# A change to a kernel

A Trainium2 kernel in Tile for eight cores. Each change is traced through the code before it is run; then its result is given, and at the end why.

## The inputs

From the reference program:

~~~python
D_MODEL = 1024
BATCH = 1
SEQ = 512
DEPTH = 2
GRID_W = 64
NORM_EPS = 1e-6
NA_HEADS = 8
NA_HEAD_DIM = 64
NA_WIDTH = NA_HEADS * NA_HEAD_DIM
NA_KH_MAX = 8
NA_KW = 16
SSD_D_INNER = D_MODEL
SSD_HEAD_DIM = 64
SSD_HEADS = SSD_D_INNER // SSD_HEAD_DIM
SSD_GROUPS = 4
SSD_STATE = 128
SSD_CONV = 4
SSD_CHUNK = 128
SSD_CONV_DIM = SSD_D_INNER + 2 * SSD_GROUPS * SSD_STATE
DT_MIN = 0.001
DT_MAX = 0.1
EVEN_SPLITS = [NA_WIDTH, 2 * NA_WIDTH, 3 * NA_WIDTH,
               3 * NA_WIDTH + SSD_D_INNER,
               3 * NA_WIDTH + SSD_D_INNER + SSD_CONV_DIM]
EVEN_IN_WIDTH = 3 * NA_WIDTH + SSD_D_INNER + SSD_CONV_DIM + 2 * SSD_HEADS
EVEN_MIX_WIDTH = NA_WIDTH + SSD_D_INNER
GQA_HEADS = 16
GQA_KV_HEADS = 4
GQA_HEAD_DIM = 64
GQA_Q_WIDTH = GQA_HEADS * GQA_HEAD_DIM
GQA_KV_WIDTH = GQA_KV_HEADS * GQA_HEAD_DIM
ODD_IN_WIDTH = GQA_Q_WIDTH + 2 * GQA_KV_WIDTH
ROPE_THETA = 10000.0
Q_BLOCK = 128
FFN_HIDDEN = -(-8 * D_MODEL // (3 * 256)) * 256
N_ODD = DEPTH // 2
~~~

The reference program's inputs, by name, type and shape, before any split over the cores:

~~~text
x: bfloat16 [1, 512, 1024]
even_mix_norm: bfloat16 [1, 1024]
even_w_in: bfloat16 [1, 1024, 4640]
na_q_norm: bfloat16 [1, 64]
na_k_norm: bfloat16 [1, 64]
na_rel_bias: bfloat16 [1, 8, 15, 31]
ssd_conv_w: bfloat16 [1, 4, 2048]
ssd_conv_b: bfloat16 [1, 2048]
ssd_dt_bias: bfloat16 [1, 2, 16]
ssd_A_log: bfloat16 [1, 2, 16]
ssd_D: bfloat16 [1, 16]
ssd_out_norm: bfloat16 [1, 1024]
even_w_out: bfloat16 [1, 1536, 1024]
odd_mix_norm: bfloat16 [1, 1024]
odd_w_qkv: bfloat16 [1, 1024, 1536]
gqa_q_norm: bfloat16 [1, 64]
gqa_k_norm: bfloat16 [1, 64]
odd_w_out: bfloat16 [1, 1024, 1024]
ffn_norm: bfloat16 [2, 1024]
ffn_w13: bfloat16 [2, 1024, 5632]
ffn_w2: bfloat16 [2, 2816, 1024]
~~~

## The kernel

This version passes the check below. Parts that the changes do not touch are left out, as marked.

~~~python
from contextlib import ExitStack
import ml_dtypes
import numpy as np
import concourse.bass as bass
from concourse import mybir
F32 = mybir.dt.float32
F16 = mybir.dt.float16
BF = mybir.dt.bfloat16
ACT = mybir.ActivationFunctionType
ALU = mybir.AluOpType
AX = mybir.AxisListType
NEG = -1.0e30
EPS = 1e-6
S = 512
D = 1024
HID = 2816
HC = HID // 8
HF = 256
GROUP = [list(range(8))]
def input_shard_spec():
    return {}
def _consts():
# ... lines 23 to 33 left out
    wm = np.where(win, 0.0, NEG)
# ... lines 35 to 39 left out
    packb = np.concatenate([ident, blk[:, 0:128:64], wm, sel.reshape(128, 1024), np.tile(mf, (1, 2)), np.tile(mb, (1, 2))],
# ... lines 41 to 48 left out
    cosT = np.cos(ang)[:, d // 2].T
    sinT = np.sin(ang)[:, d // 2].T * np.where(d % 2 == 0, -1.0, 1.0)[:, None]
    rope = np.concatenate([cosT, sinT], axis=1).astype(np.float32)
    r = np.arange(8)
    pair = (r[:, None] // 2 == r[None, :] // 2).astype(np.float32)
    return packb, packf, rope, pair
def kernel(tc, ins, outs):
# ... lines 56 to 62 left out
    toep_d = nc.dram_tensor("toep_scratch", [128, 728], BF)
    pid = nc.partition_id()
    g2 = pid // 2
    es = ExitStack()
    W = es.enter_context(tc.sbuf_pool(name="w", bufs=1))
    A = es.enter_context(tc.sbuf_pool(name="a", bufs=1))
    T = es.enter_context(tc.sbuf_pool(name="t", bufs=3))
    PS = es.enter_context(tc.psum_pool(name="ps", bufs=4))
    def mm(shape, dt=F32):
        return PS.tile(shape, dt, name="mm", tag="mm", bufs=4)
    def tp(shape, dt=F32):
        return PS.tile(shape, dt, name="tp", tag="tp", bufs=2)
    def acc(shape, dt=F32):
        return PS.tile(shape, dt, name="acc", tag="acc", bufs=2)
    def ft(name, shape=(128, S)):
        return T.tile(list(shape), F32, name=name, tag="f", bufs=6)
    def ht(name, shape=(128, S), dt=F16):
        return T.tile(list(shape), dt, name=name, tag="h", bufs=8)
    ld = nc.sync.dma_start
    V = nc.vector
# ... lines 83 to 88 stand in the diff
    packf = A.tile([128, 384], F32, name="packf")
    gmix = A.tile([128, 8], BF, name="gmix")
    C.dma_start(out=packb[:, 0:194], in_=packb_d[:, 0:194])
    C.dma_start(out=gmix[:], in_=ins["even_mix_norm"][0].rearrange("(k p) -> p k", p=128))
    for t in range(4):
        ld(out=x_sb[:, t, :], in_=x_v[:, t, :])
    w_in = ins["even_w_in"][0].rearrange("(ko p) n -> p ko n", p=128)
    w_dt = W.tile([128, 8, 18], BF, name="w_dt")
    w_xs = W.tile([128, 8, 128], BF, name="w_xs")
    w_bc = W.tile([128, 8, 2, 128], BF, name="w_bc")
    w_qkv0 = W.tile([128, 8, 3, 64], BF, name="w_qkv0")
    w_z = W.tile([128, 8, 128], BF, name="w_z")
    dtb = A.tile([128, 2, 2], BF, name="dtb")
    alog = A.tile([128, 2, 2], BF, name="alog")
    for j in range(2):
        ld(out=w_qkv0[:, :, j], in_=w_in[:, :, bass.ds(pid * 64 + 512 * j, 64)])
    ld(out=w_dt[:], in_=w_in[:, :, bass.ds(pid * 2 + 4608, 18)])
    ld(out=packf[:], in_=packf_d[:, :])
    ld(out=dtb[:], in_=ins["ssd_dt_bias"][0][:, bass.ds(pid * 2, 2)].unsqueeze(0).to_broadcast([128, 2, 2]))
    ld(out=alog[:], in_=ins["ssd_A_log"][0][:, bass.ds(pid * 2, 2)].unsqueeze(0).to_broadcast([128, 2, 2]))
    ld(out=w_bc[:, :, 0], in_=w_in[:, :, bass.ds(g2 * 128 + 3584, 128)])
    NC, NR = 16, 8
    R_CB, R_QK = 12, 15
    R_ON, R_F, R_OM, R_GQ, R_GK = 0, 1, 3, 4, 5
    crow = A.tile([NC, 128], BF, name="crow")
    rows = A.tile([NR, 128], BF, name="rows")
    P.memset(rows[:], 0.0)
    cw = ins["ssd_conv_w"][0]
    cb = ins["ssd_conv_b"]
    coffs = [pid * 128, g2 * 128 + 1024, g2 * 128 + 1536]
    ld(out=crow[R_QK:R_QK + 1, 0:64], in_=ins["na_q_norm"][:, :])
    ld(out=crow[R_QK:R_QK + 1, 64:128], in_=ins["na_k_norm"][:, :])
    ld(out=w_bc[:, :, 1], in_=w_in[:, :, bass.ds(g2 * 128 + 4096, 128)])
# ... lines 122 to 127 stand in the diff
    ld(out=packb[:, 194:1730], in_=packb_d[:, 194:1730])
    dsk = A.tile([128, 2], BF, name="dsk")
    pairm = A.tile([128, 8], F32, name="pairm")
    ld(out=dsk[:], in_=ins["ssd_D"][:, bass.ds(pid * 2, 2)].to_broadcast([128, 2]))
    ld(out=rows[R_ON:R_ON + 1, :], in_=ins["ssd_out_norm"][:, bass.ds(pid * 128, 128)])
    ld(out=rows[R_F:R_F + 2, :], in_=ins["ffn_norm"][:, bass.ds(pid * 128, 128)])
    ld(out=rows[R_OM:R_OM + 1, :], in_=ins["odd_mix_norm"][:, bass.ds(pid * 128, 128)])
    for j in range(2):
        ld(out=rows[R_GQ:R_GQ + 1, 64 * j:64 * j + 64], in_=ins["gqa_q_norm"][:, :])
        ld(out=rows[R_GK:R_GK + 1, 64 * j:64 * j + 64], in_=ins["gqa_k_norm"][:, :])
# ... lines 138 to 155 stand in the diff
    oc = bass.ds(pid * 128, 128)
    ld(out=w_os[:], in_=w_out[512:1536, oc].rearrange("(r p) n -> p r n", p=128))
    ld(out=w_on[:], in_=w_out[0:512, oc].rearrange("(r p) n -> p r n", p=64))
    w13, w2a, w2b = [], [], []
    w_qkv = W.tile([128, 8, 320], BF, name="w_qkv")
    w_oo = W.tile([128, 8, 128], BF, name="w_oo")
    rope = A.tile([128, 2, S], F32, name="rope")
    def load_ffn(l):
        w = W.tile([128, 8, 2 * HC], BF, name=f"w13_{l}")
        v = ins["ffn_w13"][l].rearrange("(ko p) n -> p ko n", p=128)
        ld(out=w[:, :, 0:HC], in_=v[:, :, bass.ds(pid * HC, HC)])
        ld(out=w[:, :, HC:2 * HC], in_=v[:, :, bass.ds(pid * HC + HID, HC)])
        w13.append(w)
        a = W.tile([128, 8, 2, 128], BF, name=f"w2a_{l}")
        b = W.tile([96, 8, 128], BF, name=f"w2b_{l}")
        v = ins["ffn_w2"][l][:, oc].rearrange("(r e) n -> e r n", e=HC)
        for j in range(2):
            ld(out=a[:, :, j], in_=v[128 * j:128 * j + 128])
        ld(out=b[:], in_=v[256:352])
        w2a.append(a)
        w2b.append(b)
    load_ffn(0)
    v = ins["odd_w_qkv"][0].rearrange("(ko p) n -> p ko n", p=128)
    ld(out=w_qkv[:, :, 0:128], in_=v[:, :, bass.ds(pid * 128, 128)])
    ld(out=w_qkv[:, :, 128:192], in_=v[:, :, bass.ds(g2 * 64 + 1024, 64)])
    ld(out=w_qkv[:, :, 192:256], in_=v[:, :, bass.ds(g2 * 64 + 1024, 64)])
    ld(out=w_qkv[:, :, 256:320], in_=v[:, :, bass.ds(g2 * 64 + 1280, 64)])
    ld(out=rope[:].rearrange("p a b -> p (a b)"), in_=rope_d[:, :])
    ld(out=w_oo[:], in_=ins["odd_w_out"][0][:, oc].rearrange("(r p) n -> p r n", p=128))
    load_ffn(1)
    identb = packb[:, 0:128]
    blk2 = packb[:, 128:130]
    wm = packb[:, 130:194]
    sel = packb[0:64, 194:1218].rearrange("p (b h l) -> p b h l", b=2, h=4)
    mask2 = packb[:, 1218:1730]
    identf = packf[:, 0:128]
    tri = packf[:, 128:256]
    swapf = packf[:, 256:384]
    identh = A.tile([128, 128], F16, name="identh")
    onesf = A.tile([128, 128], F32, name="onesf")
    onesb = A.tile([128, 1], BF, name="onesb")
    mhalf = A.tile([128, 8], F32, name="mhalf")
    GG = A.tile([128, 4, 64], BF, name="GG")
    P.memset(onesf[:], 1.0)
# ... lines 200 to 202 left out
    P.tensor_copy(identh[:], identb)
    def rsqrt(dst, src):
        P.tensor_tensor(out=dst, in0=src, in1=mhalf[:, 0:src.shape[1]], op=ALU.pow)
    def bcast_row(dst, col, t, start=True, stop=True):
        mmul(dst[:, t * 128:(t + 1) * 128], lhsT=col.to_broadcast([128, 128]), rhs=identf,
             start=start, stop=stop, skip_group_check=True)
    def proj(dst, lhs, rhs):
        for k in range(8):
            mmul(dst, lhsT=lhs(k), rhs=rhs(k), start=k == 0, stop=k == 7)
    ssq = A.tile([128, 4], F32, name="ssq0")
    xT = A.tile([128, 8, S], F16, name="xT", tag="x8c")
    for t in range(4):
        pt = mm([128, 8, 128], BF)
        for k in range(8):
            nc.tensor.transpose(pt[:, k], x_sb[:, t, k * 128:(k + 1) * 128], identb)
        junk = T.tile([128, D], BF, name="junk", tag="junk", bufs=1)
        C.activation(junk[:], x_sb[:, t], ACT.Square, accum_out=ssq[:, t:t + 1])
        V.tensor_tensor(out=xT[:, :, t * 128:(t + 1) * 128], in0=pt[:],
                        in1=gmix[:].unsqueeze(2).to_broadcast([128, 8, 128]), op=ALU.mult)
    ms0 = A.tile([128, 4], F32, name="ms0")
    rs0 = A.tile([128, 4], F32, name="rs0")
    V.tensor_scalar(ms0[:], ssq[:], 1.0 / D, EPS, ALU.mult, ALU.add)
    rsqrt(rs0[:], ms0[:])
    xk = lambda k: xT[:, k]
    qk_p = mm([128, S])
    proj(qk_p[:], lambda k: w_qkv0[:, k, 0:2].rearrange("p a b -> p (a b)"), xk)
    sq = ht("sq", dt=BF)
    C.activation(sq[:], qk_p[:], ACT.Square)
    qk_s = ft("qk_s")
    C.copy(qk_s[:], qk_p[:])
    dp = tp([128, 4, 2, 18])
    for t in range(4):
        for k in range(8):
            mmul(dp[:, t, 0], lhsT=xT[:, k, t * 128:(t + 1) * 128], rhs=w_dt[:, k], start=k == 0, stop=k == 7)
    dtr = A.tile([128, 4, 4], F32, name="dtr")
    for t in range(2):
        V.tensor_tensor(out=dtr[:, :, 2 * t:2 * t + 2], in0=dp[:, :, 0, 16 * t:16 * t + 2],
                        in1=rs0[:].unsqueeze(2).to_broadcast([128, 4, 2]), op=ALU.mult)
    n2p = tp([128, 4, 2])
    for t in range(4):
        mmul(n2p[:, t], lhsT=sq[:, t * 128:(t + 1) * 128], rhs=blk2, start=True, stop=True)
    ec0 = A.tile([128, 4], F32, name="ec0")
    V.tensor_scalar_mul(ec0[:], ms0[:], 64 * EPS)
    n2 = A.tile([128, 4, 2], F32, name="n2")
# ... lines 247 to 252 stand in the diff
    rb0 = A.tile([128, S], F32, name="rb0")
    C.copy(rb0[:], rbp[:])
    b4 = lambda ap: ap.rearrange("p a b -> p (a b)").unsqueeze(1).to_broadcast([128, 4, 4])
    V.tensor_tensor(out=dtr[:], in0=dtr[:], in1=b4(dtb[:]), op=ALU.add)
    ax = A.tile([128, 4, 4], F32, name="ax")
    nA = A.tile([128, 2, 2], F32, name="nA")
    dt = A.tile([128, 4, 4], F32, name="dt")
    lnd = A.tile([128, 4, 4], F32, name="lnd")
    av = A.tile([128, 4, 4], F32, name="av")
    V.scalar_tensor_tensor(ax[:], dtr[:], -1.0, dtr[:], ALU.mult, ALU.min)
    C.activation(nA[:], alog[:], ACT.Exp)
    C.activation(ax[:], ax[:], ACT.Exp)
    C.activation(ax[:], ax[:], ACT.Ln, bias=1.0)
# ... lines 266 to 286 stand in the diff
    q16 = A.tile([64, S], F16, name="q16")
# ... lines 288 to 295 stand in the diff
            if i < n:
                sc[i] = scores(i)
        def b(i):
            if i < n:
                mx = T.tile([128, 1], F32, name="mx", tag="mx", bufs=4)
                V.tensor_reduce(mx[:], sc[i][:], AX.X, ALU.max, negate=True)
                sm = T.tile([128, 1], F32, name="sm", tag="sm", bufs=4)
                p = ht("pr")
                if scale is None:
                    C.activation(p[:], sc[i][:], ACT.Exp, bias=mx[:], accum_out=sm[:])
                else:
                    V.tensor_tensor(out=mx[:], in0=mx[:], in1=scale(i), op=ALU.mult)
                    C.activation(p[:], sc[i][:], ACT.Exp, bias=mx[:], scale=scale(i), accum_out=sm[:])
                pr[i], st[i] = p, sm
        def c(i):
            if i < n:
                V.reciprocal(st[i][:], st[i][:])
                V.tensor_scalar_mul(pr[i][:], pr[i][:], st[i][:])
        def d(i):
            if i < n:
                pt_[i] = tp([128, 4, 128], F16)
                for k in range(4):
# ... lines 318 to 324 stand in the diff
            a(0)
            a(1)
            b(0)
            a(2)
            b(1)
            c(0)
            d(0)
        def step(i):
# ... lines 333 to 340 stand in the diff
        vp = tp([128, 4, 64])
        for t in range(4):
            for k in range(8):
                mmul(vp[:, t], lhsT=xT[:, k, t * 128:(t + 1) * 128], rhs=w_qkv0[:, k, 2], start=k == 0, stop=k == 7)
        V.tensor_tensor(out=v_sb[:], in0=vp[:], in1=rs0[:].unsqueeze(2).to_broadcast([128, 4, 64]), op=ALU.mult)
    def na_scores(t):
        s = mm([128, S])
        ts = slice(t * 128, (t + 1) * 128)
        mmul(s[:], lhsT=identb, rhs=tt[:, 7 - 2 * t:15 - 2 * t, :], start=True, stop=False)
        mmul(s[:], lhsT=q16[:, ts], rhs=k16[:], start=False, stop=True)
        return s
    hs = [slice(0, HF), slice(HF, S)]
    wj = [lambda k: w_bc[:, k, 0], lambda k: w_bc[:, k, 1], lambda k: w_xs[:, k]]
    order = [1, 2, 0]
    act, xp = {}, {}
    def silu_from(dst, half_x, eng):
        th = ft("th")
        C.activation(th[:], half_x, ACT.Tanh)
        eng.scalar_tensor_tensor(dst, th[:], 1.0, half_x, ALU.add, ALU.mult)
    def inproj(j):
        p = mm([128, S])
        proj(p[:], wj[order.index(j)], xk)
        e = A.tile([128, S + 4], F16, name=f"xp{j}")
        P.memset(e[:, 0:2], 0.0)
        P.memset(e[:, S + 2:S + 4], 0.0)
        V.tensor_tensor(out=e[:, 2:S + 2], in0=p[:], in1=rb0[:], op=ALU.mult)
        xp[j] = e
    def conv(j):
        p = mm([128, S])
        for k in range(4):
            mmul(p[:], lhsT=diag[:, 4 * j + k], rhs=xp[j][:, k:k + S], start=k == 0, stop=k == 3)
        hx = ft("hx")
        C.activation(hx[:], p[:], ACT.Identity, scale=0.5, bias=cbh[:, j:j + 1])
        a = A.tile([128, S], F16, name=f"xbc{j}")
        silu_from(a[:], hx[:], V)
        act[j] = a
    zs = A.tile([128, S], F16, name="zs")
    def zproj():
        z_p = mm([128, S])
        proj(z_p[:], lambda k: w_z[:, k], xk)
        hz = ft("hz")
        V.scalar_tensor_tensor(hz[:], z_p[:], 0.5, rb0[:], ALU.mult, ALU.mult)
# ... lines 383 to 419 left out
    def ssd(h, hf):
        Ef = A.tile([128, 4096], F16, name="ha", tag=f"ha{h}")
        E = Ef[:, hf * 1024:hf * 1024 + 1024]
        Em = E[:, 0:1024].rearrange("p (i l) -> p i l", i=4)
        sl = hs[hf]
        bc = mm([128, 2, HF])
        for dr in range(2):
            mmul(bc[:, dr], lhsT=sel[:, 0, dr * 2 + h], rhs=GTf[:, sl], start=True, stop=True)
        bd = mm([128, 2, HF])
        mmul(bd[:], lhsT=identb, rhs=mask2, start=True, stop=False, skip_group_check=True)
        for dr in range(2):
            mmul(bd[:, dr], lhsT=sel[:, 0, dr * 2 + h], rhs=GTf[:, sl], start=False, stop=False, skip_group_check=True)
        for dr in range(2):
            for t in range(2):
                mmul(bd[:, dr, t * 128:(t + 1) * 128], lhsT=GT[:, 2 * hf + t], rhs=sel[:, 1, dr * 2 + h], start=False,
                     stop=dr == 1 and t == 1, skip_group_check=True)
        o = hf * HF
        for i in range(4):
            for dr in range(2):
                hd = dr * 2 + h
                lo, hi = ((i + 1) * 128, S) if dr == 0 else (0, i * 128)
                lo, hi = max(lo, o), min(hi, o + HF)
                if hi > lo:
                    C.activation(Em[:, i, lo - o:hi - o], bc[:, dr, lo - o:hi - o], ACT.Exp, bias=GB[:, i, 1, hd:hd + 1])
        de = ht("de", (128, 2, HF))
        C.activation(de[:], bd[:], ACT.Exp)
        for t in range(2):
            V.tensor_tensor(out=Em[:, 2 * hf + t, t * 128:(t + 1) * 128], in0=de[:, 0, t * 128:(t + 1) * 128],
                            in1=de[:, 1, t * 128:(t + 1) * 128], op=ALU.add)
        V.tensor_tensor(out=Em[:], in0=Em[:], in1=CB[:, :, sl], op=ALU.mult)
        if h == 0:
            yps[hf] = acc([128, HF])
        for i in range(4):
            mmul(yps[hf][64 * h:64 * h + 64, :], lhsT=xtok[:, i, 64 * h:64 * h + 64], rhs=Em[:, i],
                 start=i == 0, stop=i == 3)
    def token_ssq(src, name, n):
        sq = ht("sq", (128, n * 128), BF)
        C.activation(sq[:], src, ACT.Square)
        p = tp([128, n])
        for t in range(n):
            mmul(p[:, t:t + 1], lhsT=sq[:, t * 128:(t + 1) * 128], rhs=onesb[:], start=True, stop=True)
        c = A.tile([128, n], F32, name=name)
        V.tensor_copy(c[:], p[:])
        return c
    ygs, ysas = {}, {}
    def ygate(hf):
        yg = A.tile([128, HF], F32, name=f"yg{hf}")
        V.scalar_tensor_tensor(yg[:], act[0][:, hs[hf]], dcol[:], yps[hf][:], ALU.mult, ALU.add)
        V.tensor_tensor(out=yg[:], in0=yg[:], in1=zs[:, hs[hf]], op=ALU.mult)
        ys = token_ssq(yg[:], f"ys{hf}", 2)
        ysa = A.tile([128, 8, 2], F32, name=f"ysa{hf}")
        with tc.collective(replica_groups=GROUP, shared_outs=[ysa[:]], sems=1, stream=f"s{hf}") as cc:
            cc.remote_dma_broadcast_einops(ysa[:], ys[:], remote_sem=cc.sems[0], repeat="R p f -> S p R f")
            cc.wait_inc(cc.sems[0], 16, acquire=[ysa[:]])
        ygs[hf], ysas[hf] = yg, ysa
    dcol = A.tile([128, 1], F32, name="dcol")
    xres = A.tile([128, S], F32, name="xres0")
    xres_g = A.tile([128, S], F32, name="xres_g")
    csw = A.tile([128, NR], F32, name="csw")
    def misc():
        pr_ = tp([128, NR], BF)
        nc.tensor.transpose(pr_[:], rows[:], identb[0:NR, 0:NR])
        V.tensor_copy(cols[:, NC:NC + NR], pr_[:])
        ps_ = tp([128, NR])
        mmul(ps_[:], lhsT=swapf, rhs=cols[:, NC:NC + NR], start=True, stop=True)
        V.tensor_copy(csw[:], ps_[:])
        V.tensor_copy(dcol[0:64], dsk[0:64, 0:1])
        V.tensor_copy(dcol[64:128], dsk[64:128, 1:2])
        xo_p = tp([128, 4, 128], BF)
# ... lines 489 to 495 stand in the diff
    na = attention(4, na_scores, v_sb, lambda t: o_p[:, t * 128:(t + 1) * 128])
    o_alls = {}
    def na_out():
        o_sb = A.tile([64, S], F16, name="o_sb")
        C.copy(o_sb[:], o_p[:])
        for hf in range(2):
            o_all = A.tile([64, 8, HF], F16, name="o_all", tag=f"oa{hf}")
            with tc.collective(replica_groups=GROUP, shared_outs=[o_all[:]], sems=1, stream=f"s{hf}") as cc:
                cc.remote_dma_broadcast_einops(o_all[:], o_sb[:, hs[hf]], remote_sem=cc.sems[0], repeat="R p f -> S p R f")
                cc.wait_inc(cc.sems[0], 16, acquire=[o_all[:]])
            o_alls[hf] = o_all
    inproj(1)
    inproj(2)
    na_v()
    na[0]()
    conv(1)
    conv(2)
    na[1]()
    inproj(0)
    decay()
    na[2]()
    cbmat(0, 2)
    conv(0)
    na[3]()
    cbmat(2, 4)
    na[4]()
    na_out()
    xtoks()
    ssd(0, 0)
# ... lines 525 to 610 stand in the diff
        with tc.collective(replica_groups=GROUP, shared_outs=[h_all[:]], sems=1, stream=f"s{hf}") as cc:
# ... lines 612 to 683 stand in the diff
        d = slice(64 * h, 64 * h + 64)
        s = mm([128, S])
        mmul(s[:], lhsT=q1[d, t * 128:(t + 1) * 128], rhs=k1[d], start=True, stop=True)
        return s
    steps = attention(8, gqa_scores, v1, lambda i: og[i // 4][64 * (i % 2):64 * (i % 2) + 64, (i // 2 % 2) * 128:(i // 2 % 2) * 128 + 128],
                      scale=lambda i: rqk[:, i // 2, i % 2:i % 2 + 1])
# ... lines 690 to 725 stand in the diff
            ts = slice(t * 128, (t + 1) * 128)
            for j in range(3):
                for r in range(8):
                    lhs = ha[:, j, r, ts] if j < 2 else hb[:, r, ts]
                    rhs = w2a[1][:, r, j] if j < 2 else w2b[1][:, r]
                    mmul(p[:, t], lhsT=lhs, rhs=rhs, start=j == 0 and r == 0, stop=j == 2 and r == 7)
            fo = A.tile([128, 128], BF, name=f"fo{hf}{t}")
            V.tensor_tensor(out=fo[:], in0=p[:, t], in1=x3t[hf][:, t], op=ALU.add)
            with tc.collective(replica_groups=GROUP, shared_outs=[fa[:, t]], sems=1, stream=f"s{t}") as cc:
# ... lines 735 to 738 stand in the diff
~~~

## The check

Each version is built for the chip and then run in the instruction-level simulator with its race detector on. The run must end, and the outputs must be finite and agree with the reference within bounds. A version can fail by a data race, a semaphore race, a deadlock, NaN or inf, wrong values, a read of memory that it has not written, or a refusal by the build. The simulator fills memory that was never written with NaN and refuses most reads of bytes that still belong to an earlier tile. Tile gives a tile its slot at its first write; tiles of one tag take their slots in the order in which the code first writes them, while other ready work may be reordered; a deadlock over slots is found when the kernel is built. The race detector takes semaphore waits and drains, with what follows from them, as order. Queue order serves between TensorE's matmuls and transposes, except in the row-tile case below; on another engine it does not order a compute instruction's write after an earlier compute instruction's read, whatever the distance. It also counts as data races, when nothing orders them, two engines on one PSUM bank and 32-partition quadrant, reads included; two matmuls from different row tiles of one tiling mode into one bank and quadrant; and two Pool instructions in which different Q7 cores both read or both write the same 16 partitions, the cores being counted from each operand's start partition. A wait on an engine's compute instruction covers its earlier compute instructions. Most reads of SBUF or PSUM bytes last written under another tensor's name are refused, padding included.

## Change 1, to the kernel above

~~~diff
--- before.py
+++ after.py
@@ -83,6 +83,16 @@
     C = nc.scalar
     P = nc.gpsimd
     mmul = nc.tensor.matmul
+    zt = A.tile([128, 728], BF, name="zt")
+    P.memset(zt[:], 0.0)
+    P.dma_start(out=toep_d[:, :], in_=zt[:])
+    flat = toep_d[:, :].flatten()[0:15 * 64 * 97]
+    tw = flat.rearrange("(y c w) -> y c w", c=64, w=97)[:, :, 0:31]
+    tr = flat.rearrange("(y e) -> y e", y=15)[:, 0:64 * 96].rearrange("y (c w) -> c y w", w=96)[:, :, 15:79]
+    rpb = ins["na_rel_bias"][0, bass.ds(pid, 1)]
+    P.dma_start(out=tw, in_=rpb[0].unsqueeze(1).to_broadcast([15, 64, 31]))
+    traw = A.tile([128, 16, 64], BF, name="traw")
+    P.memset(traw[:], 0.0)
     x_sb = A.tile([128, 4, D], BF, name="x_sb", tag="x8b")
     x_v = ins["x"][0].rearrange("(t p) d -> p t d", p=128)
     packb = A.tile([128, 1730], BF, name="packb")
@@ -122,6 +132,8 @@
     for j in range(3):
         ld(out=crow[4 * j:4 * j + 4, :], in_=cw[:, bass.ds(coffs[j], 128)])
         ld(out=crow[R_CB + j:R_CB + j + 1, :], in_=cb[:, bass.ds(coffs[j], 128)])
+    ld(out=traw[0:64, 0:15, :], in_=tr)
+    ld(out=traw[64:128, 1:16, :], in_=tr)
     ld(out=w_qkv0[:, :, 2], in_=w_in[:, :, bass.ds(pid * 64 + 1024, 64)])
     ld(out=w_xs[:], in_=w_in[:, :, bass.ds(pid * 128 + 2560, 128)])
     ld(out=w_z[:], in_=w_in[:, :, bass.ds(pid * 128 + 1536, 128)])
@@ -138,18 +150,6 @@
     ld(out=pairm[:], in_=pair_d[bass.ds(pid, 1), :].to_broadcast([128, 8]))
     xo_sb = A.tile([128, 4, 128], BF, name="xo_sb")
     ld(out=xo_sb[:], in_=x_v[:, :, bass.ds(pid * 128, 128)])
-    zt = A.tile([128, 728], BF, name="zt")
-    P.memset(zt[:], 0.0)
-    P.dma_start(out=toep_d[:, :], in_=zt[:])
-    flat = toep_d[:, :].flatten()[0:15 * 64 * 97]
-    tw = flat.rearrange("(y c w) -> y c w", c=64, w=97)[:, :, 0:31]
-    tr = flat.rearrange("(y e) -> y e", y=15)[:, 0:64 * 96].rearrange("y (c w) -> c y w", w=96)[:, :, 15:79]
-    rpb = ins["na_rel_bias"][0, bass.ds(pid, 1)]
-    P.dma_start(out=tw, in_=rpb[0].unsqueeze(1).to_broadcast([15, 64, 31]))
-    traw = A.tile([128, 16, 64], BF, name="traw")
-    P.memset(traw[:], 0.0)
-    P.dma_start(out=traw[0:64, 0:15, :], in_=tr)
-    P.dma_start(out=traw[64:128, 1:16, :], in_=tr)
     w_out = ins["even_w_out"][0]
     w_on = W.tile([64, 8, 128], BF, name="w_on")
     w_os = W.tile([128, 8, 128], BF, name="w_os")
@@ -247,6 +247,18 @@
     V.tensor_tensor(out=n2[:], in0=n2p[:], in1=ec0[:].unsqueeze(2).to_broadcast([128, 4, 2]), op=ALU.add)
     n2v = n2[:].rearrange("p a b -> p (a b)")
     rsqrt(n2v, n2v)
+    cols = A.tile([128, NC + NR], F32, name="cols")
+    pc = tp([128, NC], BF)
+    nc.tensor.transpose(pc[:], crow[:], identb[0:NC, 0:NC])
+    V.tensor_copy(cols[:, 0:NC], pc[:])
+    gqk = A.tile([128, 3], F32, name="gqk")
+    V.tensor_scalar_mul(gqk[:, 0:1], cols[:, R_QK:R_QK + 1], 1.0)
+    V.tensor_scalar_mul(gqk[64:128, 0:1], cols[64:128, R_QK:R_QK + 1], 8.0)
+    diag = A.tile([128, 12, 128], F16, name="diag")
+    for j in range(12):
+        V.tensor_scalar_mul(diag[:, j], identh[:], cols[:, j:j + 1])
+    cbh = A.tile([128, 3], F32, name="cbh")
+    V.tensor_scalar_mul(cbh[:], cols[:, R_CB:R_CB + 3], 0.5)
     rbp = tp([128, S])
     for t in range(4):
         bcast_row(rbp, rs0[:, t:t + 1], t)
@@ -266,21 +278,13 @@
     V.scalar_tensor_tensor(dt[:], dtr[:], 0.0, ax[:], ALU.max, ALU.add)
     V.tensor_scalar_max(lnd[:], dt[:], 1e-19)
     C.activation(lnd[:], lnd[:], ACT.Ln)
+    dum = A.tile([128, 1], F32, name="dum")
+    C.activation(dum[:], lnd[:, 0, 0:1], ACT.Exp, scale=0.0)
     V.scalar_tensor_tensor(av[:], dt[:], -1.0, b4(nA[:]), ALU.mult, ALU.mult)
-    cols = A.tile([128, NC + NR], F32, name="cols")
-    pc = tp([128, NC], BF)
-    nc.tensor.transpose(pc[:], crow[:], identb[0:NC, 0:NC])
-    V.tensor_copy(cols[:, 0:NC], pc[:])
-    gqk = A.tile([128, 3], F32, name="gqk")
-    V.tensor_scalar_mul(gqk[:, 0:1], cols[:, R_QK:R_QK + 1], 1.0)
-    V.tensor_scalar_mul(gqk[64:128, 0:1], cols[64:128, R_QK:R_QK + 1], 8.0)
-    diag = A.tile([128, 12, 128], F16, name="diag")
-    for j in range(12):
-        V.tensor_scalar_mul(diag[:, j], identh[:], cols[:, j:j + 1])
-    cbh = A.tile([128, 3], F32, name="cbh")
-    V.tensor_scalar_mul(cbh[:], cols[:, R_CB:R_CB + 3], 0.5)
+    tt = A.tile([128, 16, 64], BF, name="tt")
+    V.tensor_tensor(out=tt[:], in0=traw[:], in1=wm.unsqueeze(1).to_broadcast([128, 16, 64]), op=ALU.add)
     nb = ft("nb", (128, 4, 2, 64))
-    P.tensor_copy(nb[:], n2[:].unsqueeze(3).to_broadcast([128, 4, 2, 64]))
+    V.tensor_copy(nb[:], n2[:].unsqueeze(3).to_broadcast([128, 4, 2, 64]))
     rqp = tp([128, S])
     for t in range(4):
         mmul(rqp[:, t * 128:(t + 1) * 128], lhsT=nb[:, t].rearrange("p a b -> p (a b)"), rhs=identf, start=True, stop=True)
@@ -288,8 +292,6 @@
     k16 = A.tile([64, S], F16, name="k16")
     V.scalar_tensor_tensor(k16[:], qk_s[64:128], gqk[64:128, 0:1], rqp[64:128], ALU.mult, ALU.mult)
     V.scalar_tensor_tensor(q16[:], qk_s[0:64], gqk[0:64, 0:1], rqp[0:64], ALU.mult, ALU.mult)
-    tt = A.tile([128, 16, 64], BF, name="tt")
-    V.tensor_tensor(out=tt[:], in0=traw[:], in1=wm.unsqueeze(1).to_broadcast([128, 16, 64]), op=ALU.add)
     def attention(n, scores, vv, o_dst, scale=None):
         sc, pr, st, pt_, = {}, {}, {}, {}
         def a(i):
@@ -318,7 +320,7 @@
                     nc.tensor.transpose(pt_[i][:, k], pr[i][:, k * 128:(k + 1) * 128], identh[:])
         def e(i):
             pT = ht("pT", (128, 4, 128))
-            C.copy(pT[:], pt_[i][:])
+            (V.tensor_copy if i % 3 == 2 else C.copy)(pT[:], pt_[i][:])
             for k in range(4):
                 mmul(o_dst(i), lhsT=vv[:, k], rhs=pT[:, k], start=k == 0, stop=k == 3)
         def start():
@@ -333,8 +335,8 @@
             a(i + 3)
             b(i + 2)
             c(i + 1)
+            d(i + 1)
             e(i)
-            d(i + 1)
         return [start] + [lambda i=i: step(i) for i in range(n)]
     v_sb = A.tile([128, 4, 64], F16, name="v_sb")
     def na_v():
@@ -489,7 +491,7 @@
         for t in range(4):
             nc.tensor.transpose(xo_p[:, t], xo_sb[:, t], identb)
         C.copy(xres[:], xo_p[:].rearrange("p t f -> p (t f)"))
-        P.tensor_scalar_mul(xres_g[:], xres[:], rcol(R_F))
+        C.activation(xres_g[:], xres[:], ACT.Copy, scale=rcol(R_F))
     def rcol(i):
         return cols[:, NC + i:NC + i + 1]
     o_p = acc([64, S])
@@ -525,86 +527,29 @@
     zproj()
     ssd(1, 0)
     misc()
-    ygate(0)
-    ssd(0, 1)
-    ssd(1, 1)
-    ygate(1)
-    def gather_x(p, prev, prev_g, gi, gi_next, name, hf):
-        gain = rcol(gi)
-        xg = ht("xg", (128, HF))
-        V.scalar_tensor_tensor(xg[:], p[:], gain, prev_g, ALU.mult, ALU.add)
-        x = A.tile([128, HF], F32, name=f"x{name}_{hf}")
-        V.tensor_tensor(out=x[:], in0=p[:], in1=prev, op=ALU.add)
-        sc = token_ssq(x[:], f"sc{name}{hf}", 2)
-        xa = A.tile([128, 8, HF], F16, name="xa", tag=f"xa{hf}")
-        sa = A.tile([128, 8, 2], F32, name=f"sa{name}{hf}")
-        with tc.collective(replica_groups=GROUP, shared_outs=[xa[:], sa[:]], sems=2, stream=f"s{hf}") as cc:
-            cc.remote_dma_broadcast_einops(xa[:], xg[:], remote_sem=cc.sems[0], repeat="R p f -> S p R f")
-            cc.remote_dma_broadcast_einops(sa[:], sc[:], remote_sem=cc.sems[1], repeat="R p f -> S p R f")
-            cc.wait_inc(cc.sems[0], 16, acquire=[xa[:]])
-            cc.wait_inc(cc.sems[1], 16, acquire=[sa[:]])
-        ms = A.tile([128, 2], F32, name=f"ms{name}{hf}")
-        V.tensor_reduce(ms[:], sa[:].rearrange("p r t -> p t r"), AX.X, ALU.add)
-        V.tensor_scalar(ms[:], ms[:], 1.0 / D, EPS, ALU.mult, ALU.add)
-        rs = A.tile([128, 2], F32, name=f"rs{name}{hf}")
-        rsqrt(rs[:], ms[:])
-        xg_next = None
-        if gi_next is not None:
-            xg_next = T.tile([128, HF], F32, name="xgn", tag=f"xgn{hf}", bufs=1)
-            P.tensor_scalar_mul(xg_next[:], x[:], rcol(gi_next))
-        return x, xg_next, xa, ms, rs
-    def ffn_up(g, l, hf):
-        _, _, xa, ms, rs = g
-        ha = A.tile([128, 2, 8, HF], F16, name="ha2", tag=f"ha{hf}")
-        hb = A.tile([96, 8, HF], F16, name="hb", tag=f"hb{hf}")
-        rb = A.tile([128, HF], F32, name="rb", tag=f"rb{hf}")
-        w = w13[l]
-        with tc.collective(replica_groups=GROUP, shared_outs=[ha[:], hb[:]], sems=3, stream=f"s{hf}") as cc:
-            for j in range(3):
-                m = 128 if j < 2 else 96
-                gp = mm([m, HF])
-                proj(gp[:], lambda k: w[:, k, 128 * j:128 * j + m], lambda k: xa[:, k])
-                up = mm([m, HF])
-                proj(up[:], lambda k: w[:, k, HC + 128 * j:HC + 128 * j + m], lambda k: xa[:, k])
-                if j == 0:
-                    bc = tp([128, HF])
-                    for t in range(2):
-                        bcast_row(bc, rs[:, t:t + 1], t)
-                    C.copy(rb[:], bc[:])
-                gs = ft("gs", (m, HF))
-                us = ft("us", (m, HF))
-                sg = ft("sg", (m, HF))
-                V.tensor_tensor(out=gs[:], in0=gp[:], in1=rb[0:m], op=ALU.mult)
-                C.activation(sg[:], gs[:], ACT.Silu)
-                V.tensor_tensor(out=us[:], in0=up[:], in1=rb[0:m], op=ALU.mult)
-                hh = ht("hh", (m, HF))
-                V.tensor_tensor(out=hh[:], in0=sg[:], in1=us[:], op=ALU.mult)
-                dst = ha[:, j] if j < 2 else hb[:]
-                cc.remote_dma_broadcast_einops(dst, hh[:], remote_sem=cc.sems[j], repeat="R p f -> S p R f")
-            for j in range(3):
-                cc.wait_inc(cc.sems[j], 16, acquire=[ha[:, j] if j < 2 else hb[:]])
-        return ha, hb
-    def ffn_down(h, l):
-        ha, hb = h
-        p = acc([128, HF])
-        for j in range(3):
-            for r in range(8):
-                lhs = w2a[l][:, r, j] if j < 2 else w2b[l][:, r]
-                rhs = ha[:, j, r] if j < 2 else hb[:, r]
-                mmul(p[:], lhsT=lhs, rhs=rhs, start=j == 0 and r == 0, stop=j == 2 and r == 7)
-        return p
-    dum = A.tile([128, 1], F32, name="dum")
-    h_alls = {}
-    for hf in range(2):
+    manual = ExitStack()
+    ET = mybir.EngineType
+    manual.enter_context(tc.manual_schedule(engines={ET.PE, ET.Activation, ET.DVE}))
+    def warm(n):
+        d = mm([128, S])
+        for _ in range(n):
+            mmul(d[:], lhsT=identb, rhs=mask2, start=True, stop=True)
+    def run(fs):
+        for f in fs:
+            f()
+    yrs, h_alls = {}, {}
+    def gnorm_a(hf):
         ysum = T.tile([128, 8, 2], F32, name="ysum", tag="ysum", bufs=2)
         V.tensor_tensor(out=ysum[:], in0=ysas[hf][:], in1=pairm[:].unsqueeze(2).to_broadcast([128, 8, 2]), op=ALU.mult)
         yr = A.tile([128, 2], F32, name=f"yr{hf}")
         V.tensor_reduce(yr[:], ysum[:].rearrange("p r t -> p t r"), AX.X, ALU.add)
         V.tensor_scalar(yr[:], yr[:], 1.0 / 256, EPS, ALU.mult, ALU.add)
         rsqrt(yr[:], yr[:])
+        yrs[hf] = yr
+    def gnorm_b(hf):
         ynp = tp([128, HF])
         for t in range(2):
-            bcast_row(ynp, yr[:, t:t + 1], t)
+            bcast_row(ynp, yrs[hf][:, t:t + 1], t)
         hn = ht("hn", (128, HF))
         V.scalar_tensor_tensor(hn[:], ygs[hf][:], rcol(R_ON), ynp[:], ALU.mult, ALU.mult)
         h_all = A.tile([128, 8, HF], F16, name="h_all", tag=f"xa{hf}")
@@ -612,72 +557,212 @@
             cc.remote_dma_broadcast_einops(h_all[:], hn[:], remote_sem=cc.sems[0], repeat="R p f -> S p R f")
             cc.wait_inc(cc.sems[0], 16, acquire=[h_all[:]])
         h_alls[hf] = h_all
-    C.activation(dum[:], ygs[1][:, 0:1], ACT.Silu)
-    gx = [None, None]
-    for hf in range(2):
-        p = acc([128, HF])
-        for r in range(8):
-            mmul(p[:], lhsT=w_on[:, r], rhs=o_alls[hf][:, r], start=r == 0, stop=False)
-        for r in range(8):
-            mmul(p[:], lhsT=w_os[:, r], rhs=h_alls[hf][:, r], start=False, stop=r == 7)
-        gx[hf] = gather_x(p, xres[:, hs[hf]], xres_g[:, hs[hf]], R_F, R_OM, "f", hf)
-    hh_ = [ffn_up(gx[hf], 0, hf) for hf in range(2)]
+    def matmuls(dst, pairs):
+        n = len(pairs)
+        return [lambda i=i, l=l, r=r: mmul(dst, lhsT=l, rhs=r, start=i == 0, stop=i == n - 1) for i, (l, r) in enumerate(pairs)]
+    ps, xs_, xgs, xas, scs, sas, mss, rss, sqs = {}, {}, {}, {}, {}, {}, {}, {}, {}
+    def send_x(p, prev, prev_g, gi, gi_next, name, hf):
+        xg = ht("xg", (128, HF))
+        V.scalar_tensor_tensor(xg[:], p[:], rcol(gi), prev_g, ALU.mult, ALU.add)
+        xa = A.tile([128, 8, HF], F16, name="xa", tag=f"xa{hf}")
+        with tc.collective(replica_groups=GROUP, shared_outs=[xa[:]], sems=1, stream=f"s{hf}") as cc:
+            cc.remote_dma_broadcast_einops(xa[:], xg[:], remote_sem=cc.sems[0], repeat="R p f -> S p R f")
+            cc.wait_inc(cc.sems[0], 16, acquire=[xa[:]])
+        x = A.tile([128, HF], F32, name=f"x{name}_{hf}")
+        V.tensor_tensor(out=x[:], in0=p[:], in1=prev, op=ALU.add)
+        sq = ht("sq", (128, HF), BF)
+        C.activation(sq[:], x[:], ACT.Square)
+        if gi_next is not None:
+            xn = T.tile([128, HF], F32, name="xgn", tag=f"xgn{hf}", bufs=1)
+            C.activation(xn[:], x[:], ACT.Copy, scale=rcol(gi_next))
+            xgs[hf] = xn
+        xs_[hf], xas[hf], sqs[hf] = x, xa, sq
+    def send_ssq(name, hf):
+        p = tp([128, 2])
+        for t in range(2):
+            mmul(p[:, t:t + 1], lhsT=sqs[hf][:, t * 128:(t + 1) * 128], rhs=onesb[:], start=True, stop=True)
+        sc = A.tile([128, 2], F32, name=f"sc{name}{hf}")
+        V.tensor_copy(sc[:], p[:])
+        sa = A.tile([128, 8, 2], F32, name=f"sa{name}{hf}")
+        with tc.collective(replica_groups=GROUP, shared_outs=[sa[:]], sems=1, stream=f"q{hf}") as cc:
+            cc.remote_dma_broadcast_einops(sa[:], sc[:], remote_sem=cc.sems[0], repeat="R p f -> S p R f")
+            cc.wait_inc(cc.sems[0], 16, acquire=[sa[:]])
+        sas[hf] = sa
+    def recv_ssq(name, hf):
+        ms = A.tile([128, 2], F32, name=f"ms{name}{hf}")
+        V.tensor_reduce(ms[:], sas[hf][:].rearrange("p r t -> p t r"), AX.X, ALU.add)
+        V.tensor_scalar(ms[:], ms[:], 1.0 / D, EPS, ALU.mult, ALU.add)
+        rs = A.tile([128, 2], F32, name=f"rs{name}{hf}")
+        rsqrt(rs[:], ms[:])
+        mss[hf], rss[hf] = ms, rs
+    def row_rstd(hf):
+        rb = A.tile([128, HF], F32, name="rb", tag=f"rb{hf}")
+        bc = tp([128, HF])
+        for t in range(2):
+            bcast_row(bc, rss[hf][:, t:t + 1], t)
+        C.copy(rb[:], bc[:])
+        return rb
+    hids = {}
+    def up_mm(l, hf, j):
+        m = 128 if j < 2 else 96
+        w = w13[l]
+        gp = mm([m, HF])
+        proj(gp[:], lambda k: w[:, k, 128 * j:128 * j + m], lambda k: xas[hf][:, k])
+        up = mm([m, HF])
+        proj(up[:], lambda k: w[:, k, HC + 128 * j:HC + 128 * j + m], lambda k: xas[hf][:, k])
+        return gp, up
+    def up_tail(hf, j, gu, rb):
+        gp, up = gu
+        m = 128 if j < 2 else 96
+        gs = ft("gs", (m, HF))
+        us = ft("us", (m, HF))
+        sg = ft("sg", (m, HF))
+        V.tensor_tensor(out=gs[:], in0=gp[:], in1=rb[0:m], op=ALU.mult)
+        C.activation(sg[:], gs[:], ACT.Silu)
+        V.tensor_tensor(out=us[:], in0=up[:], in1=rb[0:m], op=ALU.mult)
+        hh = ht("hh", (m, HF))
+        V.tensor_tensor(out=hh[:], in0=sg[:], in1=us[:], op=ALU.mult)
+        if j == 0:
+            hids[hf] = (A.tile([128, 2, 8, HF], F16, name="ha2", tag=f"ha{hf}"), A.tile([96, 8, HF], F16, name="hb", tag=f"hb{hf}"))
+        ha, hb = hids[hf]
+        dst = ha[:, j] if j < 2 else hb[:]
+        with tc.collective(replica_groups=GROUP, shared_outs=[dst], sems=1, stream=f"h{hf}") as cc:
+            cc.remote_dma_broadcast_einops(dst, hh[:], remote_sem=cc.sems[0], repeat="R p f -> S p R f")
+            cc.wait_inc(cc.sems[0], 16, acquire=[dst])
+    def down_pairs(hf, l):
+        ha, hb = hids[hf]
+        return [(w2a[l][:, r, j] if j < 2 else w2b[l][:, r], ha[:, j, r] if j < 2 else hb[:, r]) for j in range(3) for r in range(8)]
+    def ffn_up_all(l, name, filler=None):
+        if filler:
+            filler()
+        gu = up_mm(l, 0, 0)
+        send_ssq(name, 1)
+        recv_ssq(name, 0)
+        rb = row_rstd(0)
+        up_tail(0, 0, gu, rb)
+        up_tail(0, 1, up_mm(l, 0, 1), rb)
+        up_tail(0, 2, up_mm(l, 0, 2), rb)
+        gu = up_mm(l, 1, 0)
+        recv_ssq(name, 1)
+        rb = row_rstd(1)
+        up_tail(1, 0, gu, rb)
+        up_tail(1, 1, up_mm(l, 1, 1), rb)
+        up_tail(1, 2, up_mm(l, 1, 2), rb)
+    ygate(0)
+    ssd(0, 1)
+    gnorm_a(0)
+    ssd(1, 1)
+    gnorm_b(0)
+    ygate(1)
+    C.activation(dum[:], ygs[1][:, 0:1], ACT.Silu, scale=0.0)
+    op = [acc([128, HF]), None]
+    f0 = matmuls(op[0][:], [(w_on[:, r], o_alls[0][:, r]) for r in range(8)] + [(w_os[:, r], h_alls[0][:, r]) for r in range(8)])
+    run(f0[:8])
+    warm(4)
+    gnorm_a(1)
+    run(f0[8:])
+    send_x(op[0], xres[:, hs[0]], xres_g[:, hs[0]], R_F, R_OM, "f", 0)
+    gnorm_b(1)
+    op[1] = acc([128, HF])
+    f1 = matmuls(op[1][:], [(w_on[:, r], o_alls[1][:, r]) for r in range(8)] + [(w_os[:, r], h_alls[1][:, r]) for r in range(8)])
+    run(f1[:8])
+    send_ssq("f", 0)
+    warm(4)
+    run(f1[8:])
+    send_x(op[1], xres[:, hs[1]], xres_g[:, hs[1]], R_F, R_OM, "f", 1)
+    ffn_up_all(0, "f")
     RT = A.tile([128, 2, 2, S], F32, name="RT", tag="x8b")
     w_sw = W.tile([128, 8, 256], BF, name="w_sw")
     wq2 = w_qkv[:, :, 0:256].rearrange("p k (i two) -> p k i two", two=2)
     ws2 = w_sw[:].rearrange("p k (i two) -> p k i two", two=2)
     gk8 = A.tile([128, 2], F32, name="gk8")
-    P.tensor_scalar_mul(gk8[:, 0:1], rcol(R_GK), 8.0)
-    P.tensor_scalar_mul(gk8[:, 1:2], csw[:, R_GK:R_GK + 1], 8.0)
+    V.tensor_scalar_mul(gk8[:, 0:1], rcol(R_GK), 8.0)
+    V.tensor_scalar_mul(gk8[:, 1:2], csw[:, R_GK:R_GK + 1], 8.0)
     for a in range(2):
         C.copy(ws2[:, :, :, a], wq2[:, :, :, 1 - a])
-    P.tensor_scalar_mul(RT[:, 0, 0], rope[:, 0], rcol(R_GQ))
-    P.tensor_scalar_mul(RT[:, 0, 1], rope[:, 0], gk8[:, 0:1])
-    P.tensor_scalar_mul(RT[:, 1, 0], rope[:, 1], csw[:, R_GQ:R_GQ + 1])
-    P.tensor_scalar_mul(RT[:, 1, 1], rope[:, 1], gk8[:, 1:2])
-    for hf in range(2):
-        p = ffn_down(hh_[hf], 0)
-        gx[hf] = gather_x(p, gx[hf][0][:], gx[hf][1][:], R_OM, R_F + 1, "o", hf)
+    V.tensor_scalar_mul(RT[:, 0, 0], rope[:, 0], rcol(R_GQ))
+    V.tensor_scalar_mul(RT[:, 0, 1], rope[:, 0], gk8[:, 0:1])
+    V.tensor_scalar_mul(RT[:, 1, 0], rope[:, 1], csw[:, R_GQ:R_GQ + 1])
+    V.tensor_scalar_mul(RT[:, 1, 1], rope[:, 1], gk8[:, 1:2])
+    d0, d1 = acc([128, HF]), acc([128, HF])
+    run(matmuls(d0[:], down_pairs(0, 0)))
+    send_x(d0, xs_[0][:], xgs[0][:], R_OM, R_F + 1, "o", 0)
+    f1 = matmuls(d1[:], down_pairs(1, 0))
+    run(f1[:12])
+    send_ssq("o", 0)
+    run(f1[12:])
+    send_x(d1, xs_[1][:], xgs[1][:], R_OM, R_F + 1, "o", 1)
     q1 = A.tile([128, S], F16, name="q1")
     k1 = A.tile([128, S], F16, name="k1")
     v1 = A.tile([128, 4, 64], F16, name="v1")
     rqk = A.tile([128, 4, 3], F32, name="rqk")
-    for hf in range(2):
-        _, _, xa, ms, rs = gx[hf]
-        xk = lambda k: xa[:, k]
+    qks, sws, sqq, t2s, n2ps, vps = {}, {}, {}, {}, {}, {}
+    def qk_mm(hf):
         qk = mm([128, 2, HF])
-        proj(qk[:, 0], lambda k: w_qkv[:, k, 0:128], xk)
-        proj(qk[:, 1], lambda k: w_qkv[:, k, 128:256], xk)
+        proj(qk[:, 0], lambda k: w_qkv[:, k, 0:128], lambda k: xas[hf][:, k])
+        proj(qk[:, 1], lambda k: w_qkv[:, k, 128:256], lambda k: xas[hf][:, k])
         sq = ht("sq", (128, 2, HF), BF)
         C.activation(sq[:], qk[:], ACT.Square)
+        qks[hf], sqq[hf] = qk, sq
+    def sw_mm(hf):
         sw = mm([128, 2, HF])
-        proj(sw[:, 0], lambda k: w_sw[:, k, 0:128], xk)
-        proj(sw[:, 1], lambda k: w_sw[:, k, 128:256], xk)
+        proj(sw[:, 0], lambda k: w_sw[:, k, 0:128], lambda k: xas[hf][:, k])
+        proj(sw[:, 1], lambda k: w_sw[:, k, 128:256], lambda k: xas[hf][:, k])
+        sws[hf] = sw
+    def n2_mm(hf):
         n2p = tp([128, 2, 3])
         for t in range(2):
-            mmul(n2p[:, t, 0:2], lhsT=sq[:, 0, t * 128:(t + 1) * 128], rhs=blk2, start=True, stop=True)
-            mmul(n2p[:, t, 2:3], lhsT=sq[:, 1, t * 128:(t + 1) * 128], rhs=blk2[:, 0:1], start=True, stop=True)
+            mmul(n2p[:, t, 0:2], lhsT=sqq[hf][:, 0, t * 128:(t + 1) * 128], rhs=blk2, start=True, stop=True)
+            mmul(n2p[:, t, 2:3], lhsT=sqq[hf][:, 1, t * 128:(t + 1) * 128], rhs=blk2[:, 0:1], start=True, stop=True)
+        n2ps[hf] = n2p
+    def v_mm(hf):
+        vp = acc([128, 2, 64])
+        for t in range(2):
+            for k in range(8):
+                mmul(vp[:, t], lhsT=xas[hf][:, k, t * 128:(t + 1) * 128], rhs=w_qkv[:, k, 256:320], start=k == 0, stop=k == 7)
+        vps[hf] = vp
+    def head_rstd(hf):
         ec = A.tile([128, 2], F32, name=f"ec{hf}")
-        V.tensor_scalar_mul(ec[:], ms[:], 64 * EPS)
+        V.tensor_scalar_mul(ec[:], mss[hf][:], 64 * EPS)
         rv = rqk[:, 2 * hf:2 * hf + 2]
-        V.tensor_tensor(out=rv, in0=n2p[:], in1=ec[:].unsqueeze(2).to_broadcast([128, 2, 3]), op=ALU.add)
+        V.tensor_tensor(out=rv, in0=n2ps[hf][:], in1=ec[:].unsqueeze(2).to_broadcast([128, 2, 3]), op=ALU.add)
         rvf = rv.rearrange("p a b -> p (a b)")
         rsqrt(rvf, rvf)
+    def rotate(hf):
         t1 = ft("t1", (128, 2, HF))
-        V.tensor_tensor(out=t1[:], in0=qk[:], in1=RT[:, 0, :, hs[hf]], op=ALU.mult)
+        V.tensor_tensor(out=t1[:], in0=qks[hf][:], in1=RT[:, 0, :, hs[hf]], op=ALU.mult)
         t2 = ft("t2", (128, 2, HF))
-        V.tensor_tensor(out=t2[:], in0=sw[:], in1=RT[:, 1, :, hs[hf]], op=ALU.mult)
+        V.tensor_tensor(out=t2[:], in0=sws[hf][:], in1=RT[:, 1, :, hs[hf]], op=ALU.mult)
         V.tensor_tensor(out=t2[:, 1], in0=t2[:, 1], in1=t1[:, 1], op=ALU.add)
         V.tensor_tensor(out=q1[:, hs[hf]], in0=t2[:, 0], in1=t1[:, 0], op=ALU.add)
+        t2s[hf] = t2
+    def key_scale(hf):
         rkp = tp([128, HF])
         for t in range(2):
             bcast_row(rkp, rqk[:, 2 * hf + t, 2:3], t)
-        V.tensor_tensor(out=k1[:, hs[hf]], in0=t2[:, 1], in1=rkp[:], op=ALU.mult)
-        vp = tp([128, 2, 64])
-        for t in range(2):
-            for k in range(8):
-                mmul(vp[:, t], lhsT=xa[:, k, t * 128:(t + 1) * 128], rhs=w_qkv[:, k, 256:320], start=k == 0, stop=k == 7)
-        V.tensor_tensor(out=v1[:, 2 * hf:2 * hf + 2], in0=vp[:], in1=rs[:].unsqueeze(2).to_broadcast([128, 2, 64]), op=ALU.mult)
+        V.tensor_tensor(out=k1[:, hs[hf]], in0=t2s[hf][:, 1], in1=rkp[:], op=ALU.mult)
+    def v_out(hf):
+        V.tensor_tensor(out=v1[:, 2 * hf:2 * hf + 2], in0=vps[hf][:], in1=rss[hf][:].unsqueeze(2).to_broadcast([128, 2, 64]), op=ALU.mult)
+    qk_mm(0)
+    send_ssq("o", 1)
+    sw_mm(0)
+    n2_mm(0)
+    recv_ssq("o", 0)
+    head_rstd(0)
+    v_mm(0)
+    rotate(0)
+    qk_mm(1)
+    key_scale(0)
+    v_out(0)
+    sw_mm(1)
+    n2_mm(1)
+    recv_ssq("o", 1)
+    head_rstd(1)
+    v_mm(1)
+    rotate(1)
+    C.activation(dum[:], sqq[1][:, 0, 0:1], ACT.Exp, scale=0.0)
+    key_scale(1)
+    v_out(1)
     og = [acc([128, HF]) for _ in range(2)]
     def gqa_scores(i):
         t, h = i // 2, i % 2
@@ -690,36 +775,40 @@
     oas = [None, None]
     def send_o(hf):
         og_sb = ht("og_sb", (128, HF))
-        C.copy(og_sb[:], og[hf][:])
+        V.tensor_copy(og_sb[:], og[hf][:])
         oa = A.tile([128, 8, HF], F16, name="oa", tag=f"oa{hf}")
         with tc.collective(replica_groups=GROUP, shared_outs=[oa[:]], sems=1, stream=f"s{hf}") as cc:
             cc.remote_dma_broadcast_einops(oa[:], og_sb[:], remote_sem=cc.sems[0], repeat="R p f -> S p R f")
             cc.wait_inc(cc.sems[0], 16, acquire=[oa[:]])
         oas[hf] = oa
-    for st in steps[:5]:
-        st()
+    run(steps[:6])
     send_o(0)
-    for st in steps[5:]:
-        st()
+    run(steps[6:])
     send_o(1)
-    C.activation(dum[:], og[1][:, 0:1], ACT.Silu)
-    for hf in range(2):
-        p = acc([128, HF])
-        for r in range(8):
-            mmul(p[:], lhsT=w_oo[:, r], rhs=oas[hf][:, r], start=r == 0, stop=r == 7)
-        gx[hf] = gather_x(p, gx[hf][0][:], gx[hf][1][:], R_F + 1, None, "g", hf)
-    hh_ = [ffn_up(gx[hf], 1, hf) for hf in range(2)]
-    x3t = []
-    for hf in range(2):
+    C.activation(dum[:], og[1][:, 0:1], ACT.Silu, scale=0.0)
+    op = [acc([128, HF]), None]
+    run(matmuls(op[0][:], [(w_oo[:, r], oas[0][:, r]) for r in range(8)]))
+    send_x(op[0], xs_[0][:], xgs[0][:], R_F + 1, None, "g", 0)
+    warm(4)
+    send_ssq("g", 0)
+    op[1] = acc([128, HF])
+    run(matmuls(op[1][:], [(w_oo[:, r], oas[1][:, r]) for r in range(8)]))
+    send_x(op[1], xs_[1][:], xgs[1][:], R_F + 1, None, "g", 1)
+    x3t = {}
+    def residual_t(hf):
         xp_ = tp([128, 2, 128])
         for t in range(2):
-            nc.tensor.transpose(xp_[:, t], gx[hf][0][:, t * 128:(t + 1) * 128], identf)
+            nc.tensor.transpose(xp_[:, t], xs_[hf][:, t * 128:(t + 1) * 128], identf)
         x_t = A.tile([128, 2, 128], F32, name=f"x3t{hf}")
         C.copy(x_t[:], xp_[:])
-        x3t.append(x_t)
+        x3t[hf] = x_t
+    def fill():
+        residual_t(0)
+        residual_t(1)
+    ffn_up_all(1, "g", fill)
     ov = out.rearrange("b (t p) f -> (b p) t f", p=128) if len(out.shape) == 3 else out.rearrange("(t p) f -> p t f", p=128)
     for hf in range(2):
-        ha, hb = hh_[hf]
+        ha, hb = hids[hf]
         fa = A.tile([128, 2, 8, 128], BF, name="fa", tag=f"oa{hf}")
         p = acc([128, 2, 128])
         for t in range(2):
@@ -735,4 +824,5 @@
                 cc.remote_dma_broadcast_einops(fa[:, t], fo[:], remote_sem=cc.sems[0], repeat="R p f -> S p R f")
                 cc.wait_inc(cc.sems[0], 16, acquire=[fa[:, t]])
             nc.sync.dma_start(out=ov[:, 2 * hf + t], in_=fa[:, t].rearrange("p r f -> p (r f)"))
+    manual.close()
     es.close()
~~~

### Trace

1. The hunks in order.
 - Hunks 1 to 3: `zt`, the scratch writes into `toep_d` and the `traw` memset move to the front. The two `traw` fills move from the Pool queue to `ld` (sync).
 - Hunk 4: `cols`, `pc`, `gqk`, `diag`, `cbh` move above `rbp`, so the `tp` order becomes `n2p`, `pc`, `rbp`.
 - Hunks 5 and 6: `dum` is born earlier with an Exp, `tt` moves up, and `nb` is copied by VectorE.
 - Hunks 7 and 8: `pT` is copied by VectorE when `i % 3 == 2`, and `d(i + 1)` now precedes `e(i)` (tag `tp`).
 - Hunk 9: `xres_g` moves from Pool to ScalarE.
 - Hunk 10: the rest becomes small functions under `tc.manual_schedule` for PE, Activation and DVE, with new streams `q{hf}` and `h{hf}`, `warm` matmuls in `mm`, `v_mm` in `acc`, and RT and gk8 on VectorE.
 - Hunks 11 and 12: `send_o` copies on VectorE and runs one step later, `warm` and `fill` are added, and `hids` feeds the last loop.

2. The `traw` path. Are the bytes there before sync reads them? `P.memset(zt[:], 0.0)`, the write `toep_d <- zt`, the write `tw <- rpb`, then `ld(out=traw[0:64, 0:15, :], in_=tr)`. The accesses to `toep_d` overlap, and the Trainium skill says that placing two DMAs on one queue does not order them. The earlier order therefore also had to come from tracked dependencies and semaphores, and that tracking does not rest on the issuing engine. The views are unaltered: 64 × 15 × 64 on both sides. The memset precedes both fills in code, and the fills touch disjoint partitions. Row 15 of partitions 0-63 and row 0 of 64-127 keep the memset's zero. No cast is printed here: the `tr` scratch and `traw` are both BF, so a sync-issued DMA is legal. Closed.

3. Early `cols`. `crow` rows 0-11, 12-14 and 15 are all filled by loads traced before this point; `identb` lies in the first packb load, columns 0:194. `identh` is written by `P.tensor_copy(identh[:], identb)` before. For `tp` with two slots: `dp` is read into `dtr`, `n2p` into `n2`, `pc` into `cols`, and only then comes `rbp`. Columns 16-23 of `cols` are still written in `misc`, ahead of `rcol` uses.

4. `dum` and `tt`. `lnd` is Ln of a value clamped at 1e-19, hence finite; scale 0.0 gives Exp(0). `tt` reads `traw` and `wm` (packb columns 130:194, in the first load). Its reader `na_scores` comes later. `nb` has one SBUF input with a zero step on its last dimension, which is a legal VectorE read.

5. Do `d` before `e` and two `tp` slots lock? In `start`, `d(0)` takes slot 0. Step 0: `d(1)` takes slot 1, then `e(0)` copies `pt_[0]` and frees slot 0. Step 1: `d(2)` takes slot 0, and `e(1)` frees slot 1. GQA step 6 has `d(7)` then `e(6)`; step 7 skips `d(8)` and `e(7)` frees the last. Exactly two are live within a step, and one between steps, as before the swap. The NA steps interleave `decay` and `cbmat`, whose bodies are left out; between steps they still have the same one free slot. Each `c(i+1)` precedes `d(i+1)`, so the normalised `pr` is what gets transposed. VectorE reading F16 from PSUM is legal, and the copy reads a different bank from the one `d` fills. No cycle.

6. `xres_g` by `C.activation(..., ACT.Copy, scale=rcol(R_F))`. Scale may be a [128,1] pointer operand according to the Trainium skill's ScalarE page; `cols[:, 16:24]` is copied earlier in `misc`. `rcol` is defined before `misc()` is called. The result equals the old product.

7. `acc` slots under fixed PE order. First writes: `o_p`, `yps[0]`, `yps[1]`, `op[0]`, `op[1]`, `d0`, `d1`, `vps[0]`, `vps[1]`, `og[0]`, `og[1]`, `op[0]`, `op[1]`, then two `p`.
 - `yps[1]` takes `o_p`'s slot after `C.copy(o_sb[:], o_p[:])` in `na_out`.
 - `op[0]` needs `yps[0]`, read in `ygate(0)`, which stands before it. `op[1]` needs `yps[1]`, read in `ygate(1)`.
 - `d0` and `d1` follow both `send_x` calls on `op`; `v_mm(0)` follows `send_x(d0, ...)`, and `v_mm(1)` follows `send_x(d1, ...)`.
 - `og` follows both `v_out`. `send_o(0)` comes after `steps[:6]`, that is start and steps 0-4; `og[0]` was complete at step 3.
 Each release precedes the taker in code, so in-order engines do not block on it.

8. `mm`, four slots. `up_mm` takes two; `up_tail` reads both before the next but one needs them. `qk` and `sw` for half 0 stay live until `rotate(0)`, which precedes `qk_mm(1)`. `warm` takes one slot with no reader. Could a later matmul in that bank collide across row tiles? `warm` uses all 128 rows, and the next `mm` users are `up_mm` with K = 128, so queue order on TensorE serves. Its operands `identb` and `mask2` are loaded and 512 columns fill exactly one bank. Breaking `f0` after eight matmuls is harmless, because `warm` writes an `mm` bank, so no start flag clears `acc` bits.

9. `tp` in the new part. `send_ssq` writes then VectorE copies; `row_rstd` writes then ScalarE copies; `n2_mm(0)` lives until `head_rstd(0)`, with `key_scale(0)` after it. At most two are live.

10. SBUF tags.
 - `xgn{hf}` has one buffer: in `send_x("o")` the old `xgs[hf]` is read by the `xg` instruction before `xn` is first written.
 - `xa{hf}`: `h_all` is read by `f0[8:]` before `send_x` writes `xa`; layer "o" reuse follows all `up_mm`, and "g" follows `qk_mm`, `sw_mm` and `v_mm`.
 - `ha{hf}`: Ef is 8192 B and ha2 is 2·8·256·2 = 8192 B; the last Ef reads in `ssd(1,1)` come earlier, and layer 1's tile comes after `down_pairs(hf, 0)` matmuls.
 - `x8b`: RT is 8192 B against `x_sb` 8192 B, whose reads are long past.
 - Tag `h`, eight slots: `sqs[hf]` waits for its `send_ssq`, and `sqq[1]` for the `dum` Exp. About five are live at most.
 - Tag `f`, six slots: `t1`, `t2` for one half, then the next.

11. Collectives. Could split collectives in stream `h{hf}` meet each other's waits? Three follow one another on disjoint slices without a data dependency between them. The passing kernel already has `na_out` then `ygate` on `s{hf}` with no dependency between them, and slice outputs `fa[:, t]`, so both forms are accepted by the printed code. The builder's handling of a stream's semaphores is not printed and stays a residual risk.

12. Cross-core order with blocking engines. `gnorm_a(0)` waits for `ysa`, sent in `ygate(0)`; `recv_ssq(name, 0)` waits for sums sent by an earlier `send_ssq(name, 0)`; `recv_ssq(name, 1)` follows `send_ssq(name, 1)`; `f0[8:]` needs `h_alls[0]` from `gnorm_b(0)`. Every core's send stands before the wait, and all cores run one program. `send_ssq("o", 1)` follows `qk_mm(0)`, which only needs `xas[0]`, sent earlier.

13. Values. `mss` and `rss` are overwritten by "o" before `head_rstd` and `v_out` read them. `x3t` uses the "g" `xs_`. `row_rstd` takes the half's own `rss`. `down_pairs` keeps the weight as lhsT and the hidden as rhs, as before. `dum` reads `og[1]` column 0, written by i = 4 and 5. The nine dictionaries match nine names, and `x3t` and `hids` are keyed by half.

14. Weighing: no fault was met. The riskiest new access is the sync read of `tr`, closed by the tracked write `P.dma_start(out=tw, ...)` traced before it. Next is fixed order over slots, where every release line stands ahead of its taker. What remains is unseen builder behaviour of `manual_schedule` and the extra streams. The forecast is a pass.

Verdict before the run: it passes the check (chance of passing: 77 in 100).

### Result

The version passed the check.

## Why change 1 passed

A near version produced NaN or inf:

~~~text
concourse.bass_interp.WorkerFailure: Worker process crashed during simulation: 1 (exit code 1), 2 (exit code 1), 4 (exit code 1), 5 (exit code 1), 6 (exit code 1), 7 (exit code 1), 8 (exit code 1)
Worker 1 raised bass_rust.NonfiniteError: dt.bfloat16@sq_1338_set:[[512, 128], [1, 1]]_acted has 115 nonfinite elements, 89.84375%
(The other workers' errors are in this exception's `raised`, and on stderr.)
~~~

From that version to this one:

~~~diff
--- before.py
+++ after.py
@@ -280,5 +280,5 @@
     C.activation(lnd[:], lnd[:], ACT.Ln)
     dum = A.tile([128, 1], F32, name="dum")
-    C.activation(dum[:], lnd[:, 0, 0:1], ACT.Exp)
+    C.activation(dum[:], lnd[:, 0, 0:1], ACT.Exp, scale=0.0)
     V.scalar_tensor_tensor(av[:], dt[:], -1.0, b4(nA[:]), ALU.mult, ALU.mult)
     tt = A.tile([128, 16, 64], BF, name="tt")
@@ -655,5 +655,5 @@
     gnorm_b(0)
     ygate(1)
-    C.activation(dum[:], ygs[1][:, 0:1], ACT.Silu)
+    C.activation(dum[:], ygs[1][:, 0:1], ACT.Silu, scale=0.0)
     op = [acc([128, HF]), None]
     f0 = matmuls(op[0][:], [(w_on[:, r], o_alls[0][:, r]) for r in range(8)] + [(w_os[:, r], h_alls[0][:, r]) for r in range(8)])
@@ -761,5 +761,5 @@
     v_mm(1)
     rotate(1)
-    C.activation(dum[:], sqq[1][:, 0, 0:1], ACT.Exp)
+    C.activation(dum[:], sqq[1][:, 0, 0:1], ACT.Exp, scale=0.0)
     key_scale(1)
     v_out(1)
@@ -786,5 +786,5 @@
     run(steps[6:])
     send_o(1)
-    C.activation(dum[:], og[1][:, 0:1], ACT.Silu)
+    C.activation(dum[:], og[1][:, 0:1], ACT.Silu, scale=0.0)
     op = [acc([128, HF]), None]
     run(matmuls(op[0][:], [(w_oo[:, r], oas[0][:, r]) for r in range(8)]))
~~~

The place that could most easily break is a value nobody uses: `C.activation(dum[:], sqq[1][:, 0, 0:1], ACT.Exp, scale=0.0)`. `sqq[1]` holds squares of `qk` straight from the projection, before `head_rstd` forms any normalising factor, so nothing printed bounds them to the range in which fp32 Exp is finite. An ACTIVATE computes func(scale * in + bias), by the Trainium skill's ScalarE page. With `scale=0.0` a finite input becomes 0 and the result is 1.

The near version has the same line without the scale. Its message names a `sq` tensor in bfloat16 with the pattern `[[512, 128], [1, 1]]`: a row of 2 × 256 elements, one column, 128 partitions, which is `sqq[1][:, 0, 0:1]`. It counts 115 of 128 results, 89.84375%, as nonfinite. The suffix `_acted` likely marks the value after the function. The passing run supports finite squares, since 0 times inf would give NaN.

The deciding rule comes from the message: the simulator refuses nonfinite values in an activation's result, even in a tile that no printed line reads. On a chip an inf in `dum` would reach no output by the printed lines; not run.

The trace in hindsight. The forecast was right. It rested on steps 2, 5, 7 and 12, where the tracked writes precede the `tr` reads, releases precede their takers and sends precede their waits. The value risk was only partly closed: step 4 tested `dum` on `lnd`, step 13 only named the writers of `og[1]` column 0, and step 10 met the Exp on `sqq[1]` only as a slot reader, so the input that overflows unscaled was never tested for range.

Step 8 is false in "the next `mm` users are `up_mm`": after the first `warm(4)` the next `mm` user is the second `warm(4)`, also with K = 128, so its finding stands.

Step 1 misnumbers the last hunks. The diff has 13: the streams `q{hf}` and `h{hf}`, `v_mm` and `RT` stand in hunk 11, the `send_o` change in hunk 12, and hunk 13 only adds `manual.close()`.

Step 5's "as before the swap" holds only between steps: with `e(i)` ahead of `d(i + 1)`, one live `pt_` tile sufficed within a step. Its finding of no cycle stands.

Steps 5 and 11 rested on left-out `decay` and `cbmat` bodies and unseen stream handling; the pass settles both for this schedule in the simulator.

To carry over. When a change adds a dummy activation only for its side effect, check that the function stays finite on the operand it borrows, especially Exp on unnormalised squares; for a function that is finite at 0, such as Exp or Silu, a scale of 0.0 makes any finite input safe.
